# A change to a kernel

A Trainium2 kernel in raw Bass. Each change is traced through the code before it is run; then its result is given, and at the end why.

## The inputs

From the reference program:

~~~python
D_MODEL = 1024
BATCH = 1
SEQ = 512
DEPTH = 2
EPS = 1e-6
ROPE_THETA = 10000.0
NEG = -1e30
TINY = 1e-30
Q_BLOCK = 128
NSA_HEADS = 8
NSA_KV_GROUPS = 2
NSA_HEAD_DIM = 64
CMP_BLOCK = 32
CMP_STRIDE = 16
CMP_HIDDEN = 4 * NSA_HEAD_DIM
SLC_BLOCK = 64
SLC_TOPK = 16
N_LOCAL_FORCED = 2
FORCE_BONUS = 1e4
SLC_Q_BLOCK = 64
WINDOW = 512
MLA_HEADS = 8
MLA_Q_LORA = 256
MLA_KV_LORA = 128
MLA_NOPE = 64
MLA_ROPE = 32
MLA_V = 64
D_FF = 4 * D_MODEL
NSA_Q_COLS = NSA_HEADS * NSA_HEAD_DIM
NSA_KV_COLS = 2 * NSA_KV_GROUPS * NSA_HEAD_DIM
NSA_GATE_COLS = 3 * NSA_HEADS
IN_SPLITS = (NSA_Q_COLS, NSA_KV_COLS, NSA_KV_COLS, NSA_KV_COLS, NSA_GATE_COLS,
             MLA_Q_LORA, MLA_KV_LORA, MLA_ROPE, D_MODEL, D_MODEL)
IN_COLS = sum(IN_SPLITS)
kernel_name = 'hybrid_nsa_mla_gated_block'
_gather_bg = jax.vmap(jax.vmap(lambda t, i: t[i]))
_drawn_inputs = setup_inputs
def setup_inputs(seed: int = 0) -> dict:
    key = jax.random.key(seed)
    ks = jax.random.split(key, 20)
    L = DEPTH
    hd = NSA_HEAD_DIM
    def nrm(k, shape, scale):
        return jax.random.normal(k, shape, jnp.float32) * scale
    def gain(k, shape):
        return 1.0 + nrm(k, shape, 0.02)
    return {
        'x': nrm(ks[0], (BATCH, SEQ, D_MODEL), 1.0),
        'attn_norm': gain(ks[1], (L, D_MODEL)),
        'w_in': nrm(ks[2], (L, D_MODEL, IN_COLS), D_MODEL ** -0.5),
        'cmp_pe': nrm(ks[3], (L, 2, CMP_BLOCK, hd), 0.1),
        'cmp_w1': nrm(ks[4], (L, 2, CMP_BLOCK * hd, CMP_HIDDEN), (CMP_BLOCK * hd) ** -0.5),
        'cmp_w2': nrm(ks[5], (L, 2, CMP_HIDDEN, hd), CMP_HIDDEN ** -0.5),
        'nsa_w_o': nrm(ks[6], (L, NSA_Q_COLS, D_MODEL), NSA_Q_COLS ** -0.5),
        'mla_q_norm': gain(ks[7], (L, MLA_Q_LORA)),
        'mla_kv_norm': gain(ks[8], (L, MLA_KV_LORA)),
        'mla_w_uq': nrm(ks[9], (L, MLA_Q_LORA, MLA_HEADS * (MLA_NOPE + MLA_ROPE)), MLA_Q_LORA ** -0.5),
        'mla_w_ukv': nrm(ks[10], (L, MLA_KV_LORA, MLA_HEADS * (MLA_NOPE + MLA_V)), MLA_KV_LORA ** -0.5),
        'mla_w_o': nrm(ks[11], (L, MLA_HEADS * MLA_V, D_MODEL), (MLA_HEADS * MLA_V) ** -0.5),
        'w_out': nrm(ks[12], (L, D_MODEL, D_MODEL), D_MODEL ** -0.5),
        'mlp_norm': gain(ks[13], (L, D_MODEL)),
        'w_up': nrm(ks[14], (L, D_MODEL, D_FF), D_MODEL ** -0.5),
        'w_down': nrm(ks[15], (L, D_FF, D_MODEL), D_FF ** -0.5),
        'final_norm': gain(ks[16], (D_MODEL,)),
    }
def setup_inputs(seed=0):
    import zlib
    import numpy as np
    out = dict(_drawn_inputs(seed))
    spreads = {}
    factors = {'attn_norm': 8.0,
     'cmp_pe': 2.711,
     'mla_q_norm': 8.0,
     'mla_kv_norm': 8.0,
     'final_norm': 2.846}
    for name, (base, spread) in spreads.items():
        noise = np.random.default_rng([zlib.crc32(name.encode()), seed]).standard_normal(out[name].shape)
        drawn = base * np.exp(spread * noise) if base else spread * noise
        out[name] = jnp.asarray(drawn.astype(out[name].dtype))
    for name, factor in factors.items():
        out[name] = (out[name] * factor).astype(out[name].dtype)
    return out
~~~

## The kernel

This version passes the check below. Parts that the changes do not touch are left out, as marked.

~~~python
from contextlib import ExitStack
import concourse.bass as bass
from concourse import mybir
F32 = mybir.dt.float32
R32 = mybir.dt.float32r
BF16 = mybir.dt.bfloat16
ACT = mybir.ActivationFunctionType
ALU = mybir.AluOpType
AX = mybir.AxisListType
P = 128
L = 2
S = 512
D = 1024
KT = D // P
QT = S // P
HD = 64
HEADS = 8
PAIRS = HEADS // 2
N_CMP = (S - 32) // 16 + 1
NC = 32
# ... lines 21 to 32 left out
UNIT = {item: u for u, item in enumerate(UNITS)}
# ... lines 34 to 42 left out
SN = {u: n for n, u in enumerate(SMALL)}
BN = {u: b for b, u in enumerate(BIG)}
NS, NB = len(SMALL), len(BIG)
# ... lines 46 to 53 left out
NSA_JOBS = [(t, e, br, qt) for t in range(PAIRS) for e in range(2) for br in range(2) for qt in reversed(range(QT))]
MLA_JOBS = [(t, e, 0, qt) for t in range(PAIRS) for e in range(2) for qt in reversed(range(QT))]
JOBS = NSA_JOBS + MLA_JOBS
NJ, NSA_NJ = len(JOBS), len(NSA_JOBS)
# ... lines 58 to 65 left out
PROB_ROWS = [0, 1, 2, 3, 6]
PIECES = 4
FIRST_STEPS = [0, 0, 1, 1, 2, 3, 4, 5, 6, 7, 8, 9]
# ... lines 69 to 71 left out
for n in range(len(DURING) * PIECES):
    at = FIRST_STEPS[n] if n < 3 * PIECES else 11 + (n - 3 * PIECES) * 4 // 3
    FILL[at].append((DURING[n // PIECES], n % PIECES))
for item, steps in ((("MLA", 1), (65, 66, 67, 71)), (("MLA", 2), (73, 74, 75, 78)), (("WA", 0), (76, 77, 79, 80)),
                    (("MLA", 3), (81, 82, 83, 86)), (("WA", 1), (84, 85, 87, 88)), (("WA", 2), (90, 91, 93, 94)),
                    (("WA", 3), (96, 97, 98, 99))):
# ... lines 78 to 139 left out
class Chain:
    def __init__(self, eng, sem):
        self.eng, self.sem, self.n = eng, sem, 0
    def restart(self):
        self.eng.sem_clear(self.sem)
        self.n = 0
    def mark(self, ins):
        ins.then_inc(self.sem, 1)
        self.n += 1
    def wait(self):
        self.eng.wait_ge(self.sem, self.n)
def build(nc, units, units_n, params, x_in, tables, cf32, cmasks, gates_dram, out):
    ctx = ExitStack()
    with ctx:
        def sb(name, shape, dt):
            return ctx.enter_context(nc.sbuf_tensor(name, shape, dt))
        def bank(name):
            return ctx.enter_context(nc.psum_tensor(name, [P, 512], F32))
        def sem(name):
            return ctx.enter_context(nc.semaphore(name))
# ... lines 160 to 168 left out
        with nc.sbuf_tensor("narrow", [P, 2, 2, 1024], R32) as narrow:
# ... lines 170 to 174 left out
        F = sb("F", [P, 8, S], F32)
# ... lines 176 to 190 left out
        nmx = sb("nmx", [P, 4], F32)
        sums = sb("sums", [P, 4], F32)
        rsum = sb("rsum", [P, 8], F32)
        QS = area[:, 0:4096].rearrange("p (h n) -> p h n", h=HEADS)
        KN = area[:, 4096:8192].rearrange("p (g b c n) -> p b g c n", b=2, g=2, c=2)
        VN = area[:, 8192:10240].rearrange("p (t b g n) -> p t b g n", t=QT, b=2, g=2)
# ... lines 197 to 204 left out
        kcmp = area_b[:, S + PT_STEP:S + PT_STEP + 4 * NC].rearrange("p (c n) -> p c n", c=2)
        HV = area_b[:, 4352:5376].rearrange("p (c j g n) -> p c j g n", c=2, j=2, g=2)
        ident, mask01 = constf[:, 0, :], constf[:, 1, :].rearrange("p (q n) -> p q n", q=QT)
        identb, causal = constb[:, 0, :], constb[:, 1, :]
# ... lines 209 to 211 left out
        G = [bank("G0"), bank("G1")]
        SB = [bank("S0"), bank("S1")]
        TP = [bank("T0"), bank("T1")]
        O = [bank("O0"), bank("O1")]
        PS = G + TP + O
# ... lines 217 to 222 stand in the diff
        def wslot(u):
            return narrow[:, SN[u] % 2] if u in SN else wsplit[:, BN[u] % 2]
        def staged(u):
            return stage_n[:, SN[u] % 2, :] if u in SN else stage[:, BN[u] % 2, :]
        def split_begins(eng, l, u, f=0):
# ... lines 228 to 246 left out
        def b_tile(m):
            return (SB + TP)[m % 4]
        def pt_view(slot, c, qt):
            if qt < 3:
                t = PT[:, slot, c, 0:QT * PT_STEP].rearrange("p (k n) -> p k n", n=PT_STEP)
                return t[:, 0:qt + 1, qt * P:(qt + 1) * P]
            t = PT[:, slot, c, P:P + QT * PT_STEP].rearrange("p (k n) -> p k n", n=PT_STEP)
            return t[:, 0:QT, 2 * P:3 * P]
        def tp_view(i, qt):
            return TP[i][:, 0:(qt + 1) * P].rearrange("p (k n) -> p k n", n=P)
        def closes(j):
            t, e, br, qt = JOBS[j]
            if qt > 0 or (j < NSA_NJ and br == 0):
                return None
            return (0 if j < NSA_NJ else HEADS) + 2 * t + e
        def score_tile(j):
            qt = JOBS[j][3]
            n = 3 * (j // QT) + min(j % QT, 2)
            at = 2 * P if qt == 0 else 0
            return SB[n % 2][:, at:at + (qt + 1) * P]
        def o_place(n, c):
            tile, half = n // 2, slice(64 * (n % 2), 64 * (n % 2) + 64)
            return on[half, c, tile, :] if tile < 3 else xg[half, c, tile, :]
        late_gate = [E[:, 2, :], E[:, 3, :], F[:, 1, :], F[:, 2, :], F[:, 3, :], F[:, 0, :]]
        def late_gate_here(eng, l, m):
            eng.wait_ge(s_gld[m % 6], l * (32 if m % 6 < 2 else 16) + 16 * (m // 6 + 1))
        def prob(j, w):
            return F[:, PROB_ROWS[j % len(PROB_ROWS)], 0:w]
        s_const, s_init = sems("s_const", "s_init")
        s_params = sem("s_params")
        s_x = sems("s_x0", "s_x1", "s_x2", "s_x3")
        s_w = sems("s_w0", "s_w1")
        s_wn = sems("s_wn0", "s_wn1")
        s_whi, s_whin = sems("s_whi", "s_whin")
        s_wlon = sems("s_wlon0", "s_wlon1")
        s_wlo = sems("s_wlo0", "s_wlo1")
        s_wused = sem("s_wused")
        s_first = sem("s_first")
# ... lines 285 to 291 stand in the diff
        s_cosd, s_rot, s_roped = sems("s_cosd", "s_rot", "s_roped")
        s_rhi, s_rlo, s_kl = sems("s_rhi", "s_rlo", "s_kl")
        s_vhi, s_vlo = sems("s_vhi", "s_vlo")
        s_cc, s_tb, s_tbhi, s_tblo = sems("s_cc", "s_tb", "s_tbhi", "s_tblo")
        s_tgT, s_tg, s_gt = sems("s_tgT", "s_tg", "s_gt")
        s_pe1, s_swap, s_kpe = sems("s_pe1", "s_swap", "s_kpe")
        s_csq, s_cms, s_crms, s_cdiag, s_cspread = sems("s_csq", "s_cms", "s_crms", "s_cdiag", "s_cspread")
        s_cf, s_chi, s_clo = sems("s_cf", "s_chi", "s_clo")
        s_ty = sem("s_ty")
        s_gst = sems("s_gst0", "s_gst1")
        s_ald = sems("s_ald0", "s_ald1")
        s_gld = sems("s_gld0", "s_gld1", "s_gld2", "s_gld3", "s_gld4", "s_gld5")
        s_hcp, s_hsum, s_ht, s_hs = sems("s_hcp", "s_hsum", "s_ht", "s_hs")
        s_hT, s_hThi = sems("s_hT", "s_hThi")
        s_kchi = sem("s_kchi")
        s_cs, s_cmax, s_cexp, s_cw = sems("s_cs", "s_cmax", "s_cexp", "s_cw")
        s_cT, s_cThi = sems("s_cT", "s_cThi")
        s_scores, s_max, s_exp, s_rsum, s_scl = sems("s_scores", "s_max", "s_exp", "s_rsum", "s_scl")
        s_trans, s_phi, s_plo = sems("s_trans", "s_phi", "s_plo")
        s_pv = sem("s_pv")
        s_ohi, s_ofree, s_olo = sems("s_ohi", "s_ofree", "s_olo")
        s_mready, s_mhi, s_mlo = sems("s_mready", "s_mhi", "s_mlo")
        s_mab, s_mg, s_mghi, s_mglo = sems("s_mab", "s_mg", "s_mghi", "s_mglo")
        s_hsq, s_hhi, s_hlo = sems("s_hsq", "s_hhi", "s_hlo")
        s_fin, s_out = sems("s_fin", "s_out")
        s_stand = sem("s_stand")
        s_carry = sem("s_carry")
        s_dvec = sem("s_dvec")
# ... lines 320 to 358 left out
        def _(pool):
# ... lines 360 to 367 left out
            with pool.Fori(0, L) as l:
                def key_rest(br):
                    pool.wait_ge(s_rhi, l * 6 + (br + 1))
# ... lines 371 to 376 left out
                def scale(j):
                    pool.wait_ge(s_rsum, l * (NJ // 2) + (j // 2 + 1))
                    pool.sem_inc(s_stand, 1)
                    t, e, br, qt = JOBS[j]
                    p, col = prob(j, (qt + 1) * P), (1 + br) * HEADS + 2 * t + e
                    pool.tensor_scalar(p, p, rsum[:, j % 8:j % 8 + 1], gt[:, qt, col:col + 1] if j < NSA_NJ else 1.0,
                                       ALU.mult, ALU.mult).then_inc(s_scl, 1)
# ... lines 384 to 387 left out
                def store_gate(i):
                    pool.wait_ge(s_ty, l * NGATE + (i + 1))
                    pool.sem_inc(s_stand, 1)
                    pool.dma_start(gates_dram[i], Y[:, i % 2, :]).then_inc(s_gst[i % 2], 16)
                def output_rest(n, scaled):
                    half_ = slice(64 * (n % 2), 64 * (n % 2) + 64)
                    pool.wait_ge(s_scl, l * NJ + scaled)
# ... lines 395 to 398 left out
                def mla_key_rest(p, scaled):
                    pool.wait_ge(s_scl, l * NJ + scaled)
# ... lines 401 to 410 left out
                def load_gate(m):
# ... lines 412 to 416 left out
                    pool.sem_inc(s_stand, 1)
                    pool.dma_start(E[:, 2 + m % 2, :], gates_dram[m]).then_inc(s_ald[m % 2], 16)
                def load_late_gate(m):
# ... lines 420 to 422 left out
                    elif m < 6:
                        pool.wait_ge(s_plo, l * NJ + LATE_ROW[m])
                    else:
                        pool.wait_ge(s_mab, l * KT + (m - 5))
                    pool.sem_inc(s_stand, 1)
# ... lines 428 to 472 left out
        def _(act):
            def split_hi(l, u, f=0):
                split_begins(act, l, u, f)
                act.activation(wslot(u)[:, 0, :], staged(u), ACT.Copy).then_inc(s_whin if u in SN else s_whi, 1)
            def square(n, m, x_ready, gain):
# ... lines 478 to 481 left out
                act.activation(xg[:, 0, m, :], x[:, m, :], ACT.Copy, scale=gain).then_inc(s_xhi, 1)
            def root(n):
                act.wait_ge(s_ms, n + 1)
                act.activation(rc[:, 1, :], SB[1][:, 0:QT], ACT.Sqrt, scale=1.0 / D, bias=eps).then_inc(s_rms, 1)
            def spread(n):
                act.wait_ge(s_spread, n + 1)
                act.activation(rs[:, :], SB[0][:, :], ACT.Copy).then_inc(s_rs, 1)
            for i in range(4):
                act.dma_start(x[:, 2 * i:2 * i + 2, :], x_in[:, 2 * i:2 * i + 2, :]).then_inc(s_x[i], 16)
            act.wait_ge(s_eps, 1)
# ... lines 492 to 497 left out
            with act.Fori(0, L) as l:
# ... lines 499 to 508 left out
                def q_hi(t):
# ... lines 510 to 512 left out
                    act.activation(QS[64:128, 2 * t + 1, :], q[64:128], ACT.Copy, scale=NSA_SCALE).then_inc(s_rhi, 1)
                def k_hi(br):
                    act.wait_ge(s_roped, l * 7 + (2 + br))
# ... lines 516 to 520 left out
                def v_hi():
                    act.wait_ge(s_rs, l * 2 + 1)
                    act.wait_ge(s_wused, l * NU + (UNIT["V", 1] + 1 + WUSED0))
                    for tt in range(QT):
                        src = SB[tt // 2][:, 256 * (tt % 2):256 * (tt % 2) + 256].rearrange("p (a n) -> p a n", n=HD)
                        dst = VN[:, tt, :, :, 0:HD].rearrange("p b g n -> p (b g) n")
# ... lines 527 to 540 left out
                def blocks_hi(kind):
                    act.wait_ge(s_tb, l * 2 + (kind + 1))
                    act.activation(TB[:, kind, :, 0, :], tbf.rearrange("p (j n) -> p j n", j=16), ACT.Copy)\
                        .then_inc(s_tbhi, 1)
                def nsa_gates():
                    act.wait_ge(s_tgT, l + 1)
                    act.activation(gt[:, :, :], g_tile(("GT", 0))[:, 0:QT * 24].rearrange("p (q n) -> p q n", q=QT),
                                   ACT.Tanh, scale=0.5).then_inc(s_tg, 1)
                def swap_key():
                    act.wait_ge(s_pe1, l + 1)
                    act.activation(F[64:96, 6, :], kpe[96:128, :], ACT.Copy)
                    act.activation(F[96:128, 6, :], kpe[64:96, :], ACT.Copy).then_inc(s_swap, 1)
# ... lines 553 to 555 left out
                def c_root():
                    act.wait_ge(s_cms, l + 1)
                    for kind in range(2):
                        ins = act.activation(crc[:, 1, kind, :], g_tile(("CM", 0))[:, QT * kind:QT * kind + QT], ACT.Sqrt,
                                             scale=1.0 / (128 if kind else 256), bias=eps)
                    ins.then_inc(s_crms, 1)
                def c_hi(c):
                    act.wait_ge(s_cf, l * 3 + (c + 1))
# ... lines 564 to 575 stand in the diff
                    if kind == 0:
                        act.activation(HK[:, 0, :, :].rearrange("p j n -> p (j n)"), hT, ACT.Copy, scale=0.5)\
                            .then_inc(s_hThi, 1)
                    else:
                        dst = HV[:, 0, :, :, :].rearrange("p j g (r n) -> p (j g) r n", n=NC)
                        src = hT.rearrange("p (a n) -> p a n", n=NC).unsqueeze(2).broadcast_to([P, 4, 4, NC])
                        act.activation(dst, src, ACT.Copy, scale=0.5).then_inc(s_hThi, 1)
                def kc_hi():
                    act.wait_ge(s_wused, l * NU + (UNIT["W2K", 0] + 1 + WUSED0))
                    act.activation(kcmp[:, 0, :], g_tile(("W2K", 0))[:, 0:64], ACT.Copy).then_inc(s_kchi, 1)
                def vc_hi():
                    act.wait_ge(s_wused, l * NU + (UNIT["W2V", 0] + 1 + WUSED0))
                    for b in range(4):
                        rows = slice(32 * b, 32 * b + 32)
                        src = g_tile(("W2V", 0))[rows, 0:2 * HD].rearrange("p (g n) -> p g n", g=2)
                        ins = act.activation(vblk[rows, :, b, 0:HD], src, ACT.Copy)
                    ins.then_inc(s_kchi, 1)
                def compressed_exp(i):
                    act.wait_ge(s_kpe, l + 1)
                    act.wait_ge(s_cmax, l * 2 + (i + 1))
                    act.activation(E[:, 3 + i, :], F[:, 4 + i, :], ACT.Exp).then_inc(s_cexp, 1)
                def compressed_hi(gr):
                    act.wait_ge(s_cT, l * 2 + (gr + 1))
                    act.activation(pcT[:, gr, 0, :], g_tile(("WT", gr))[:, :], ACT.Copy).then_inc(s_cThi, 1)
                def probs_hi(j):
                    hp, qt = j // QT, JOBS[j][3]
                    act.wait_ge(s_trans, l * NJ + (j + 1))
                    if hp >= 2:
                        act.wait_ge(s_pv, l * NHP + (hp - 1))
                    act.activation(pt_view(hp % 2, 0, qt), tp_view(j % 2, qt), ACT.Copy).then_inc(s_phi, 1)
# ... lines 606 to 612 stand in the diff
                    act.wait_ge(s_pv, l * NHP + (j // QT + 1))
                    if n >= 2:
                        act.wait_ge(s_olo, l * NHEAD + (n - 1))
                    if n == 6:
                        act.wait_ge(s_wused, l * NU + (UNIT["GATE", NGATE - 1] + 1 + WUSED0))
                    act.activation(F[half_, 4, :], O[n % 2][64:128, :], ACT.Copy)
                    act.activation(o_place(n, 0), O[n % 2][0:64, :], ACT.Copy).then_inc(s_ohi, 1)
                def gate_tanh(i):
                    emptied(("GATE", i))
                    act.activation(Y[:, i % 2, :], Y[:, i % 2, :], ACT.Tanh, scale=0.5).then_inc(s_ty, 1)
                def mla_begin(p):
                    act.wait_ge(s_scores, l * NJ + QK_AFTER[p])
                    if p < 2:
                        for e in range(2):
                            ins = act.activation(MK[64:128, p, e, 0, :], kpe[64:128, :], ACT.Copy)
                        ins.then_inc(s_mhi, 1)
                def mla_q(p, e):
                    emptied(("MQ", p, e))
                    act.activation(MQ[:, p % 2, e, 0, :], E[:, e, :], ACT.Copy).then_inc(s_mhi, 1)
                def mla_k(p):
                    act.wait_ge(s_mready, l * 12 + (3 * p + 3))
                    for e in range(2):
                        ins = act.activation(MK[0:64, p % 2, e, 0, :], g_tile(("MK", p, 0))[64 * e:64 * e + 64, :], ACT.Copy)
# ... lines 636 to 732 left out
                for m in range(KT):
# ... lines 734 to 736 left out
                    act.activation(H[:, 0, m, :], F[:, 6 + m % 2, :], ACT.Copy).then_inc(s_mghi, 1)
# ... lines 738 to 760 left out
        def _(dve):
# ... lines 762 to 768 left out
            def norm_sum(n, m, gain):
                dve.wait_ge(s_sq, n * KT + (m + 1))
                if m > 0:
                    if m > 1:
                        dve.wait_ge(s_sqadd, n * KT + m)
                    dve.tensor_tensor(F[:, 2, :], F[:, 2, :], F[:, m % 2, :], ALU.add).then_inc(s_sqadd, 2 if m == 1 else 1)
                dve.wait_ge(s_xhi, n * KT + (m + 1))
                rest(xg[:, 1, m, :], x[:, m, :], gain, xg[:, 0, m, :]).then_inc(s_xlo, 1)
            def norm_diagonals(n):
# ... lines 778 to 781 left out
                dve.tensor_tensor(F[:, 3, :].rearrange("p (q n) -> p q n", q=QT), ident.unsqueeze(1).broadcast_to([P, QT, P]),
                                  rc[:, 0, :].unsqueeze(2).broadcast_to([P, QT, P]), ALU.mult).then_inc(s_diag, 1)
            dve.sem_inc(s_gfree, GFREE0)
            dve.memset(eps, EPS).then_inc(s_eps, 1)
# ... lines 786 to 790 left out
            dve.tensor_copy(constb[:, :, :].rearrange("p c n -> p (c n)"), F[:, 4, 0:3 * P]).then_inc(s_masks, 1)
            with dve.Fori(0, L) as l:
                def evac(tile, unit, dst):
                    dve.wait_ge(s_wused, l * NU + (UNIT[unit] + 1 + WUSED0))
                    dve.tensor_tensor(dst, g_tile(tile)[:, :], rs[:, :], ALU.mult).then_inc(s_gfree, 1)
                def own(item):
                    dve.wait_ge(s_gfree, l * NG + (TILE[item] + 1 + GFREE0))
                def q_lo(t):
# ... lines 799 to 801 left out
                    rest(QS[0:64, 2 * t + 1, :], q[64:128], NSA_SCALE, QS[64:128, 2 * t + 1, :]).then_inc(s_rlo, 1)
                def cosines(r):
# ... lines 804 to 807 left out
                    dve.tensor_tensor(F[:, 2 + r % 2, :], g_tile(ROPED[r])[:, :], cosR, ALU.mult).then_inc(s_cosd, 1)
                def rotated(r):
                    dve.wait_ge(s_rot, l * 7 + (r + 1))
                    dve.tensor_tensor(F[:, r % 2, :], F[:, r % 2, :], sinR, ALU.mult).then_inc(s_gfree, 1)
# ... lines 812 to 818 left out
                    dve.tensor_tensor(F[:, 4 + r % 2, :], F[:, 2 + r % 2, :], F[:, r % 2, :], ALU.add).then_inc(s_roped, 1)
# ... lines 820 to 844 left out
                def key_products():
                    own(("MISC", 0))
                    dve.tensor_tensor(kpe[64:128, :], E[64:128, 5, :], tabM[64:128, :], ALU.mult).then_inc(s_pe1, 1)
                def key_sum():
                    dve.wait_ge(s_swap, l + 1)
                    dve.tensor_tensor(kpe[64:128, :], kpe[64:128, :], F[64:128, 6, :], ALU.add).then_inc(s_kpe, 1)
                def nsa_gates():
                    dve.wait_ge(s_tg, l + 1)
                    dve.tensor_scalar(gt[:, :, :], gt[:, :, :], 0.5, 0.5, ALU.mult, ALU.add).then_inc(s_gfree, 1)
                def c_diagonals():
# ... lines 855 to 857 left out
                    dve.sem_inc(s_gfree, 1)
                    for kind in range(2):
                        ins = dve.tensor_tensor(csq[:, kind, :].rearrange("p (q n) -> p q n", q=QT),
                                                ident.unsqueeze(1).broadcast_to([P, QT, P]),
                                                crc[:, 0, kind, :].unsqueeze(2).broadcast_to([P, QT, P]), ALU.mult)
                    ins.then_inc(s_cdiag, 1)
                def c_norm(c):
                    dve.wait_ge(s_cspread, l * 2 + (c // 2 + 1))
                    gain = par[:, PR_QN + c:PR_QN + c + 1]
                    dve.scalar_tensor_tensor(E[:, c, :], E[:, c, :], gain, g_tile(("CB", c // 2))[:, :],
                                             ALU.mult, ALU.mult).then_inc(s_cf, 1)
                    if c > 0:
                        dve.wait_ge(s_cf, l * 3 + (c + 1))
                        dve.sem_inc(s_gfree, 1)
                def c_lo(c):
# ... lines 873 to 886 stand in the diff
                    if kind == 0:
                        ins = rest(HK[:, 1, :, :].rearrange("p j n -> p (j n)"), hT, 0.5,
                                   HK[:, 0, :, :].rearrange("p j n -> p (j n)"))
                    else:
                        hi = HV[:, 0, :, :, :].rearrange("p j g (r n) -> p (j g) r n", n=NC)
# ... lines 892 to 899 left out
                def vc_lo():
                    dve.wait_ge(s_kchi, l * 2 + 2)
                    for b in range(4):
                        rows = slice(32 * b, 32 * b + 32)
# ... lines 904 to 906 left out
                def compressed_max(i):
# ... lines 908 to 916 left out
                    dve.sem_inc(s_gfree, 1)
                def compressed_weights(i, part):
                    e4 = E[:, 3 + i, :].rearrange("p (q h n) -> p q h n", q=2, h=HEADS)
                    e3 = E[:, 3 + i, :].rearrange("p (a n) -> p a n", n=NC)
                    m4 = mask01[:, 2 * i:2 * i + 2, :].unsqueeze(2).broadcast_to([P, 2, HEADS, NC])
                    tot = small[:, 2 + i, 0:16]
                    if part == 0:
                        dve.wait_ge(s_cexp, l * 2 + (i + 1))
                        chain.mark(dve.tensor_tensor(e4, e4, m4, ALU.mult))
                    elif part == 1:
                        chain.wait()
                        chain.mark(dve.tensor_reduce(tot, e3, AX.X, ALU.add))
# ... lines 929 to 932 left out
                    else:
                        chain.wait()
                        own(("GT", 0))
                        chain.mark(dve.tensor_tensor(tot.rearrange("p (q h) -> p q h", q=2),
                                                     tot.rearrange("p (q h) -> p q h", q=2),
                                                     gt[:, 2 * i:2 * i + 2, 0:HEADS], ALU.mult))
                        chain.wait()
                        dve.tensor_tensor(e3, e3, tot.unsqueeze(2).broadcast_to([P, 16, NC]), ALU.mult).then_inc(s_cw, 1)
                def compressed_lo(gr):
                    dve.wait_ge(s_cThi, l * 2 + (gr + 1))
# ... lines 943 to 953 stand in the diff
                def probs_lo(j):
                    slot, qt = (j // QT) % 2, JOBS[j][3]
                    dve.wait_ge(s_phi, l * NJ + (j + 1))
                    dve.tensor_tensor(pt_view(slot, 1, qt), tp_view(j % 2, qt), pt_view(slot, 0, qt), ALU.subtract)\
                        .then_inc(s_plo, 1)
                def output_lo(n):
                    half_ = slice(64 * (n % 2), 64 * (n % 2) + 64)
                    dve.wait_ge(s_ohi, l * NHEAD + (n + 1))
                    dve.tensor_tensor(F[half_, 5, :], O[n % 2][0:64, :], o_place(n, 0), ALU.subtract)\
                        .then_inc(s_ofree, 1)
                    if n == NHEAD - 1:
                        dve.wait_ge(s_ofree, l * NHEAD + NHEAD)
                        dve.wait_ge(s_olo, l * NHEAD + (NHEAD - 1))
                        dve.tensor_tensor(o_place(n, 1), F[half_, 5, :], F[half_, 4, :], ALU.add).then_inc(s_olo, 1)
                def mla_rotate(p, e):
# ... lines 969 to 971 left out
                    dve.tensor_tensor(E[:, e, :], g_tile(("MQ", p, e))[:, :], tabM, ALU.mult).then_inc(s_gfree, 1)
                def gated_half(m):
# ... lines 974 to 986 left out
                    dve.scalar_tensor_tensor(half_out[m], E[:, 2 + m % 2, :], 1.0, g_tile(("A", m))[:, :], ALU.add,
                                             ALU.mult).then_inc(s_gfree, 1)
# ... lines 989 to 1011 left out
                for u, item in enumerate(PREFIX):
                    name, i = item
                    if u == 0:
                        split_lo(l, BIG[2])
                        dve.wait_ge(s_rs, l * 2 + 1)
                        dve.tensor_tensor(cosR, cosN, rs[:, :], ALU.mult)
                        dve.tensor_tensor(sinR, sinN, rs[:, :], ALU.mult).then_inc(s_tab, 1)
# ... lines 1019 to 1027 left out
                        evac(item, item, E[:, i, :])
                    if name == "MISC":
                        evac(item, item, E[:, 5, :])
                        key_products()
                    if item == ("GATE", 0):
# ... lines 1033 to 1038 stand in the diff
                        evac(item, item, Y[:, i % 2, :])
                    if 0 < u and u in BN and item not in (("GATE", FIRST_GATE - 1), ("VC", 0)):
                        split_lo(l, BIG[BN[u] + 2])
                    if name == "VC":
                        blocks(0)
# ... lines 1044 to 1068 left out
                    if item == ("GATE", 0):
                        split_lo(l, UNIT["W2K", 0])
                        q_lo(3)
                    if item == ("W1", 7):
                        hidden_sum(1)
                        hidden(1)
                    if item in (("GATE", 3), ("GATE", 4)):
# ... lines 1076 to 1081 stand in the diff
                    if i % 2 == 0 and 0 <= i - LAG_SUM < NJ:
                        sums_of(i - LAG_SUM)
                    if 0 <= i - LAG_SPLIT < NJ:
                        probs_lo(i - LAG_SPLIT)
                    if i == 0:
# ... lines 1087 to 1089 left out
                    for t in EMPTY_AT[i]:
# ... lines 1091 to 1093 left out
                        if name == "GATE":
# ... lines 1095 to 1111 left out
                for m in range(KT):
# ... lines 1113 to 1125 left out
                    dve.tensor_tensor(F[:, 6 + m % 2, :], F[:, 4 + m % 2, :], half_out[m], ALU.add).then_inc(s_mg, 1)
# ... lines 1127 to 1147 left out
                def down(f, k, splits=True):
                    dve.wait_ge(s_wused, l * NU + f * U_QUARTER + (U_MLP + KT + k + 1 + WUSED0))
                    dve.tensor_tensor(x[:, k, :], x[:, k, :], last_tile(k)[:, :], ALU.add).then_inc(s_gfree, 1)
# ... lines 1151 to 1163 left out
            for half in range(2):
                q = slice(2 * half, 2 * half + 2)
                dve.tensor_tensor(F[:, 3, 256 * half:256 * half + 256].rearrange("p (q n) -> p q n", q=2),
                                  ident.unsqueeze(1).broadcast_to([P, 2, P]),
                                  rc[:, 0, q].unsqueeze(2).broadcast_to([P, 2, P]), ALU.mult).then_inc(s_diag, 1)
# ... lines 1169 to 1175 left out
            for m in range(KT // 2):
                scaled(m, 1, slice(256, 512)).then_inc(s_fin, 1)
            for m in range(KT // 2, KT):
                scaled(m, 0, slice(0, 256))
                scaled(m, 1, slice(256, 512)).then_inc(s_fin, 1)
        @block.tensor
        def _(pe):
# ... lines 1183 to 1201 left out
            def spread(n):
                pe.wait_ge(s_diag, n + 1)
                pe.matmul(SB[0][:, :], ones[:, :], F[:, 3, :], start=True, stop=True).then_inc(s_spread, 1)
            pe.sem_inc(s_wused, WUSED0)
            with pe.Fori(0, L) as l:
# ... lines 1207 to 1216 left out
                def values_of(hf):
                    u = UNIT["V", hf]
                    unit(u)
                    for tt in range(QT):
                        dst = SB[tt // 2][:, 256 * (tt % 2):256 * (tt % 2) + 256]
                        for k in range(4):
                            a, b = rows(xg, 4 * hf + k), wtile(u, k, 256)
                            cols = slice(tt * P, (tt + 1) * P)
                            pe.matmul(dst, a(0)[:, cols], b(0), start=hf == 0 and k == 0 and tt % 2 == 0, stop=False,
                                      skip_group_check=True)
                            pe.matmul(dst, a(0)[:, cols], b(1), start=False, stop=False, skip_group_check=True)
                            ins = pe.matmul(dst, a(1)[:, cols], b(0), start=False, stop=hf == 1 and k == 3,
                                            skip_group_check=True)
                    ins.then_inc(s_wused, 1)
                def gates_T():
                    free(("GT", 0))
                    pe.wait_ge(s_pe1, l + 1)
                    pe.sem_inc(s_carry, 1)
                    for tt in range(QT):
                        ins = pe.transpose(g_tile(("GT", 0))[:, 24 * tt:24 * tt + 24], E[0:24, 5, tt * P:(tt + 1) * P],
                                           ident[0:24, 0:24])
                    ins.then_inc(s_tgT, 1)
                def hidden(i):
# ... lines 1240 to 1243 left out
                    for c in range(4):
                        j = 4 * (i % 4) + c
                        for b in range(2):
                            ins = pe.matmul(O[kind][:, 0:256], TB[:, kind, j, :, :].rearrange("p c n -> p (c n)"), wtile(u, c, 256)(b),
                                            start=j == 0 and b == 0, stop=j == 15 and b == 1)
                    ins.then_inc(s_wused, 1)
                def hidden_T(kind):
                    free(("HT", kind))
                    pe.wait_ge(s_hs, l * 2 + (kind + 1))
# ... lines 1253 to 1259 stand in the diff
                    free(("W2K", 0))
                    emptied(("HT", 0))
                    for c in range(2):
                        ins = three(g_tile(("W2K", 0))[:, 0:64], wtile(UNIT["W2K", 0], c), lambda b: HK[:, b, c, :],
                                    c == 0, c == 1)
# ... lines 1265 to 1274 left out
                def compressed_scores(i, piece):
                    dst, q2 = g_tile(("CS", i)), piece // 4
                    qt = 2 * i + q2
                    if piece == 0:
                        free(("CS", i))
                        emptied(("W2K", 0))
                        pe.wait_ge(s_masks, 1)
# ... lines 1282 to 1293 left out
                def weights_T(gr):
                    free(("WT", gr))
                    pe.wait_ge(s_cw, l * 2 + 2)
                    for qt in range(QT):
                        cols = (qt % 2) * 256 + gr * P
# ... lines 1299 to 1316 left out
                def gate(i, piece):
                    u, dst = UNIT["GATE", i], g_tile(("GATE", i))[:, :]
# ... lines 1319 to 1325 left out
                def mla(p, piece):
# ... lines 1327 to 1331 left out
                    dst = g_tile(tile_of(("MLA", p), piece))
# ... lines 1333 to 1336 left out
                    elif piece == 2:
                        three(dst[:, :], wtile(u, 4), rows(cn, 2), True, True).then_inc(s_mready, 1)
# ... lines 1339 to 1345 left out
                for item in PREFIX:
# ... lines 1347 to 1350 left out
                    elif name == "W1":
                        hidden(i)
                    elif name == "W2K":
                        compressed_keys()
                    elif name == "W2V":
                        continue
                    elif name == "GATE":
                        gate_ahead(i)
                    elif name == "KC":
# ... lines 1360 to 1363 left out
                    elif name == "VC":
# ... lines 1365 to 1368 left out
                        c_mean_squares()
                    if item == ("MISC", 0):
                        c_spread(0)
                        c_spread(1)
                    if item == ("W1", 3):
                        gates_T()
                    if item == ("GATE", 0):
                        hidden_T(0)
                def products(i, opens):
                    t, e, br, qt = JOBS[i]
                    w = (qt + 1) * P
# ... lines 1380 to 1412 stand in the diff
                        pe.wait_ge(s_plo, l * NJ + (j - 1))
                    else:
                        pe.wait_ge(s_gfree, l * NG + (LAST_T[j] + 1 + GFREE0))
                    for kt in range(JOBS[j][3] + 1):
                        ins = pe.transpose(TP[j % 2][:, kt * P:(kt + 1) * P], prob(j, S)[:, kt * P:(kt + 1) * P], ident)
                    ins.then_inc(s_trans, 1)
                def values(j):
                    t, e, br, kt = JOBS[j]
                    nsa, slot = j < NSA_NJ, (j // QT) % 2
                    n = (0 if nsa else HEADS) + 2 * t + e
                    dst = O[n % 2]
                    opens = kt == QT - 1 and br == 0
                    pe.wait_ge(s_plo, l * NJ + (j + 1))
                    if opens and n == 1:
                        emptied(("WT", 1))
                    if opens and n >= 2:
                        pe.wait_ge(s_ofree, l * NHEAD + (n - 1))
                    if opens and not nsa and e == 0:
                        emptied(("MV", t, 0))
                    if nsa and br == 1 and kt == 0:
                        gr, b = t // 2, 2 * (t % 2) + e
                        emptied(("WT", gr))
                        for c in range(2):
                            pe.matmul(dst[:, :], vblk[:, gr, b, :], pcT[:, gr, c, :], start=False, stop=False,
                                      skip_group_check=True)
                    v = VN[:, kt, br, t // 2, :] if nsa else MV[t % 2][:, kt, e, :]
                    for c in range(2):
                        ins = pe.matmul(dst[:, kt * P:S], v, PT[:, slot, c, kt * S:(kt + 1) * S - kt * P],
                                        start=opens and c == 0, stop=closes(j) is not None and c == 1,
                                        skip_group_check=True)
# ... lines 1443 to 1549 left out
            for half in range(2):
                cols = slice(256 * half, 256 * half + 256)
# ... lines 1552 to 1554 left out
                pe.matmul(SB[half][:, cols], ones[:, :], F[:, 3, cols], start=True, stop=True).then_inc(s_spread, 1)
# ... lines 1556 to 1559 left out
def _units(w):
# ... lines 1561 to 1564 left out
    for l in range(L):
        wi, w1, w2 = w["w_in"][l], w["cmp_w1"][l], w["cmp_w2"][l]
        def put(u, slab):
            dst = narrow[l * NS + SN[u]] if u in SN else slabs[l * NB + BN[u]]
# ... lines 1569 to 1584 left out
        for kind in range(2):
# ... lines 1586 to 1605 left out
def _params(w):
    import numpy as np
    cols = []
# ... lines 1609 to 1611 left out
        for kind in range(2):
            cols.append(w["cmp_pe"][l, kind].reshape(16, P).T)
    cols.append(w["final_norm"].reshape(-1, P).T)
    return np.ascontiguousarray(np.concatenate(cols, axis=1))
# ... lines 1616 to 1646 left out
    ins = {k: nc.dram_tensor(k, v.shape, mb.dt.from_np(v.dtype), kind="ExternalInput").ap() for k, v in arrays.items()}
# ... lines 1648 to 1652 left out
~~~

## The check

Each version is built for the chip and then run in the instruction-level simulator with its race detector on. The run must end, and the outputs must be finite and agree with the reference within bounds. A version can fail by a data race, a semaphore race, a deadlock, NaN or inf, wrong values, a read of memory that it has not written, or a refusal by the build. The simulator fills memory that was never written with NaN and refuses most reads of bytes that still belong to an earlier tile. The race detector takes semaphore waits and drains, with what follows from them, as order. Queue order serves between TensorE's matmuls and transposes, except in the row-tile case below; on another engine it does not order a compute instruction's write after an earlier compute instruction's read, whatever the distance. It also counts as data races, when nothing orders them, two engines on one PSUM bank and 32-partition quadrant, reads included; two matmuls from different row tiles of one tiling mode into one bank and quadrant; and two Pool instructions in which different Q7 cores both read or both write the same 16 partitions, the cores being counted from each operand's start partition. A wait on an engine's compute instruction covers its earlier compute instructions. Most reads of SBUF or PSUM bytes last written under another tensor's name are refused, padding included.

## Change 1, to the kernel above

~~~diff
--- before.py
+++ after.py
@@ -217,6 +217,8 @@
         def sems(*names):
             return [sem(n) for n in names]
         eps = small[:, 0, 16:17]
+        hid_a, hid_b = F[0:64, 6, 0:256], F[0:64, 6, 256:512]
+        maskrow = F[:, 7, :]
         tbf = E[:, 3:5, :].rearrange("p a n -> p (a n)")
         half_out = [E[:, 4, :], E[:, 5, :], Y[:, 0, :], Y[:, 1, :], rs[:, :], kpe[:, :], E[:, 0, :], E[:, 1, :]]
         final = [F[:, 4, :], F[:, 5, :], F[:, 6, :], F[:, 7, :], F[:, 0, :], F[:, 1, :], Y[:, 0, :], Y[:, 1, :]]
@@ -285,7 +287,8 @@
         s_gfree = sem("s_gfree")
         s_par = sem("s_par")
         s_sq, s_sqadd = sems("s_sq", "s_sqadd")
-        s_eps, s_masks = sems("s_eps", "s_masks")
+        s_eps, s_masks, s_maskrow = sems("s_eps", "s_masks", "s_maskrow")
+        s_mstand = sem("s_mstand")
         s_ms, s_rms, s_rec, s_diag, s_spread, s_rs = sems("s_ms", "s_rms", "s_rec", "s_diag", "s_spread", "s_rs")
         s_tab = sem("s_tab")
         s_xhi, s_xlo = sems("s_xhi", "s_xlo")
@@ -564,12 +567,10 @@
                     act.activation(cn[:, 0, c, :], E[:, c, :], ACT.Copy).then_inc(s_chi, 1)
                 def hidden_copy(kind):
                     act.wait_ge(s_wused, l * NU + (UNIT["W1", 4 * kind + 3] + 1 + WUSED0))
-                    act.activation(F[0:64, 6, 256 * kind:256 * kind + 256], O[kind][64:128, 0:256], ACT.Copy)\
-                        .then_inc(s_hcp, 1)
+                    act.activation(hid_a, O[kind][64:128, 0:256], ACT.Copy).then_inc(s_hcp, 1)
                 def hidden_tanh(kind):
-                    cols = slice(256 * kind, 256 * kind + 256)
                     act.wait_ge(s_hsum, l * 2 + (kind + 1))
-                    act.activation(F[0:64, 6, cols], F[0:64, 7, cols], ACT.Tanh, scale=0.5).then_inc(s_ht, 1)
+                    act.activation(hid_a, hid_b, ACT.Tanh, scale=0.5).then_inc(s_ht, 1)
                 def hidden_hi(kind):
                     act.wait_ge(s_hT, l * 2 + (kind + 1))
                     hT = g_tile(("HT", kind))[:, 0:128]
@@ -606,7 +607,7 @@
                 def exps(i):
                     w = (JOBS[i][3] + 1) * P
                     act.wait_ge(s_max, l * NJ + (i + 1))
-                    act.activation(prob(i, w), score_tile(i), ACT.Exp, bias=nmx[:, i % 4:i % 4 + 1],
+                    act.activation(prob(i, w), prob(i, w), ACT.Exp, bias=nmx[:, i % 4:i % 4 + 1], scale=-1.0,
                                    accum_out=sums[:, i % 4:i % 4 + 1]).then_inc(s_exp, 1)
                 def output_hi(j, n):
                     half_ = slice(64 * (n % 2), 64 * (n % 2) + 64)
@@ -873,14 +874,11 @@
                     dve.wait_ge(s_chi, l * 3 + (c + 1))
                     dve.tensor_tensor(cn[:, 1, c, :], E[:, c, :], cn[:, 0, c, :], ALU.subtract).then_inc(s_clo, 1)
                 def hidden_sum(kind):
-                    cols = slice(256 * kind, 256 * kind + 256)
                     dve.wait_ge(s_hcp, l * 2 + (kind + 1))
-                    dve.tensor_tensor(F[0:64, 7, cols], O[kind][0:64, 0:256], F[0:64, 6, cols], ALU.add).then_inc(s_hsum, 1)
+                    dve.tensor_tensor(hid_b, O[kind][0:64, 0:256], hid_a, ALU.add).then_inc(s_hsum, 1)
                 def hidden(kind):
-                    cols = slice(256 * kind, 256 * kind + 256)
                     dve.wait_ge(s_ht, l * 2 + (kind + 1))
-                    dve.scalar_tensor_tensor(F[0:64, 7, cols], F[0:64, 6, cols], 1.0, F[0:64, 7, cols], ALU.add, ALU.mult)\
-                        .then_inc(s_hs, 1)
+                    dve.scalar_tensor_tensor(hid_b, hid_a, 1.0, hid_b, ALU.add, ALU.mult).then_inc(s_hs, 1)
                 def hidden_lo(kind):
                     dve.wait_ge(s_hThi, l * 2 + (kind + 1))
                     hT = g_tile(("HT", kind))[:, 0:128]
@@ -943,11 +941,15 @@
                     dve.tensor_tensor(pcT[:, gr, 1, :], g_tile(("WT", gr))[:, :], pcT[:, gr, 0, :], ALU.subtract)\
                         .then_inc(s_gfree, 1)
                 def max_of(i):
+                    w = (JOBS[i][3] + 1) * P
                     dve.wait_ge(s_scores, l * NJ + (i + 1))
                     if JOBS[i][3] == 0:
+                        if i >= len(PROB_ROWS):
+                            dve.wait_ge(s_trans, l * NJ + (i + 1 - len(PROB_ROWS)))
                         dve.wait_ge(s_exp, l * NJ + i)
-                    dve.tensor_reduce(nmx[:, i % 4:i % 4 + 1], score_tile(i), AX.X, ALU.max, negate=True)\
-                        .then_inc(s_max, 1)
+                    dve.sem_inc(s_mstand, 1)
+                    dve.tensor_tensor_reduce(prob(i, w), score_tile(i), maskrow[:, S - w:S], -1.0, 1e38, ALU.add, ALU.min,
+                                             nmx[:, i % 4:i % 4 + 1]).then_inc(s_max, 1)
                 def sums_of(j):
                     dve.wait_ge(s_exp, l * NJ + (j + 2))
                     dve.reciprocal(rsum[:, j % 8:j % 8 + 2], sums[:, j % 4:j % 4 + 2]).then_inc(s_rsum, 1)
@@ -1033,6 +1035,9 @@
                         hidden_lo(0)
                     if item == ("GATE", 2):
                         kc_lo()
+                    if item == ("GATE", 1):
+                        dve.memset(maskrow[:, 0:S - P], 0.0)
+                        dve.tensor_copy(maskrow[:, S - P:S], causal).then_inc(s_maskrow, 1)
                     if name == "GATE":
                         if i >= 2:
                             dve.wait_ge(s_gst[i % 2], l * (16 * KT) + 16 * (i // 2))
@@ -1076,6 +1081,7 @@
                         compressed_max(i - 3)
                     for n in SMALL_AT.get(item, []):
                         split_lo(l, SMALL[n])
+                dve.wait_ge(s_maskrow, l + 1)
                 for i in range(STEPS):
                     if i < NJ:
                         max_of(i)
@@ -1253,7 +1259,7 @@
                     pe.sem_inc(s_carry, 1)
                     for c in range(2):
                         ins = pe.transpose(g_tile(("HT", kind))[:, 64 * c:64 * c + 64],
-                                           F[0:64, 7, 256 * kind + P * c:256 * kind + P * c + P], ident[0:64, 0:64])
+                                           hid_b[:, P * c:P * c + P], ident[0:64, 0:64])
                     ins.then_inc(s_hT, 1)
                 def compressed_keys():
                     unit(UNIT["W2K", 0])
@@ -1380,33 +1386,28 @@
                     dst = score_tile(i)
                     if i < NSA_NJ:
                         for c in range(2):
-                            pe.matmul(dst, QS[:, 2 * t + e, qt * P:w], KN[:, br, t // 2, c, 0:w],
-                                      start=opens and c == 0, stop=False, skip_group_check=True)
+                            ins = pe.matmul(dst, QS[:, 2 * t + e, qt * P:w], KN[:, br, t // 2, c, 0:w],
+                                            start=opens and c == 0, stop=c == 1, skip_group_check=True)
                     else:
                         a, b = lambda c: MQ[:, t % 2, e, c, qt * P:w], lambda c: MK[:, t % 2, e, c, 0:w]
                         pe.matmul(dst, a(0), b(0), start=opens, stop=False, skip_group_check=True)
                         pe.matmul(dst, a(0), b(1), start=False, stop=False, skip_group_check=True)
-                        pe.matmul(dst, a(1), b(0), start=False, stop=False, skip_group_check=True)
+                        ins = pe.matmul(dst, a(1), b(0), start=False, stop=True, skip_group_check=True)
+                    ins.then_inc(s_scores, 1)
                 def scores(i):
                     t, e, br, qt = JOBS[i]
                     if qt == 0:
                         return
                     if i % QT == 0 and i > 0:
-                        pe.wait_ge(s_exp, l * NJ + (i - 2))
+                        pe.wait_ge(s_max, l * NJ + (i - 2))
                     elif i >= 2:
-                        pe.wait_ge(s_exp, l * NJ + (i - 1))
+                        pe.wait_ge(s_max, l * NJ + (i - 1))
                     if i >= NSA_NJ and qt == QT - 1:
                         pe.wait_ge(s_mlo, l * NMLO + (MLO["MQ", t, e] + 1))
                         emptied(("MK", t, 0))
                     products(i, True)
-                    if qt > 1:
-                        pe.matmul(score_tile(i)[:, qt * P:qt * P + P], identb, causal, start=False, stop=True,
-                                  skip_group_check=True).then_inc(s_scores, 1)
-                    else:
+                    if qt == 1:
                         products(i + 1, False)
-                        bank = SB[(3 * (i // QT) + 2) % 2]
-                        pe.matmul(bank[:, P:3 * P], identb, causal.unsqueeze(1).broadcast_to([P, 2, P]), start=False,
-                                  stop=True, skip_group_check=True).then_inc(s_scores, 2)
                 def turn(j):
                     pe.wait_ge(s_scl, l * NJ + (j + 1))
                     if j >= 2:
~~~

### Trace

1. Hunks in order.
   - New views `hid_a`, `hid_b` (F row 6, partitions 0:64, two 256-column halves) and `maskrow` (F row 7).
   - New semaphores `s_maskrow` and `s_mstand`.
   - ACT `hidden_copy` and `hidden_tanh` use the shared views for both kinds.
   - ACT `exps` reads and writes `prob(i, w)` with `scale=-1.0` and no longer reads PSUM.
   - DVE `hidden_sum` and `hidden` use the shared views.
   - DVE `max_of` becomes a `tensor_tensor_reduce` that reads `score_tile(i)` and `maskrow`, and writes `prob(i, w)` and `nmx`.
   - DVE writes `maskrow` at item ("GATE", 1) and waits `s_maskrow` before the steps.
   - PE `hidden_T` reads `hid_b`.
   - PE `products` now increments `s_scores` per job. The causal matmuls go, and the score-bank waits change from `s_exp` to `s_max`.

2. Arithmetic of the new max.
   - `(score + mask) * -1.0` goes to `prob`, and the min with start 1e38 goes to `nmx`, which is minus the row maximum.
   - `exps` computes exp(-1 * prob + nmx), which is exp(score + mask - max).
   - For qt=3, w=512 and the slice is `maskrow[:, 0:512]`. For qt=0, w=128 and the slice is `maskrow[:, 384:512]`, the causal block alone.
   - The diagonal block is the last 128 columns of each width, so the mask lands correctly.

3. Operand rules. `score_tile(i)` is the only tensor input in PSUM, and `maskrow` and `prob` are in SBUF. The PSUM page of the Trainium skill allows VectorE at most one PSUM tensor input, so the operand set is legal. All operands start at partition 0.

4. Is `maskrow` written before its first read?
   - The `memset` and the `tensor_copy` of `causal` come at GATE 1, and the copy increments `s_maskrow`.
   - `dve.wait_ge(s_maskrow, l + 1)` stands before step 0 and covers both.
   - `causal` was written by DVE before the loop. DVE's later `s_diag` leads through PE's `s_spread` to ACT's `s_rs`, on which DVE waits with `l * 2 + 1`. That orders the read after the write.

5. `nmx[:, i % 4]`: is `exps(i - 4)` done before `max_of(i)` rewrites the slot, now that PE no longer waits on `s_exp`?
   - At i=4k+3 the branch `dve.wait_ge(s_exp, l * NJ + i)` covers exps up to i-1.
   - For i=4, 5 and 6 the needed counts are 1, 2 and 3. The wait at i=3 already demanded 3.
   - The slot reuse is ordered for every i.

6. `prob` rows: DVE is now their first writer, five jobs after the previous use.
   - For i=7, `s_trans` must reach 3, which means the transposes of job 2 have ended. That releases row 2 for job 7.
   - For the other qt values, the order must come from `s_scores` following an earlier `turn` on PE's in-order stream. The step lag of `turn` is among the left-out lines, so this cannot be closed from the print.

7. `hid_a` and `hid_b` are shared by both kinds.
   - `hidden_copy(1)` waits for `s_wused` of ("W1", 7), while `hidden_T(0)` is issued at PE item ("GATE", 0).
   - Whether GATE 0 stands before W1 7 in `PREFIX` is left out, as is the place of `hidden_T(1)` relative to job 4, which writes row 6. No finding rests on these.

8. Score tiles, with real numbers.
   - `score_tile` uses `n = 3 * (j // QT) + min(j % QT, 2)`.
   - Job 0 (qt=3) has n=0 and bank SB[0]. Job 1 (qt=2) has n=1 and bank SB[1].
   - Job 2 (qt=1) has n=2, bank SB[0], columns 0:256.
   - Job 3 (qt=0) also has n=2, bank SB[0], columns 256:384.
   - Jobs 2 and 3 therefore share one bank on all four quadrants.

9. Accumulation bits in that shared bank.
   - Job 2 opens with `start=True` and clears the bank's bits. Its own columns are then set.
   - Job 3 starts with `start=False` on columns whose bits are clear, so c=0 overwrites and c=1 adds. Its values are right.

10. When does DVE first read that bank? `scores(2)` on PE waits `s_max >= 1`, then runs `products(2, True)`, whose last matmul does `ins.then_inc(s_scores, 1)` and brings `s_scores` to 3. With `qt == 1` the next line is `products(3, False)`. The printed body of `products` has no wait, and neither has `scores` between the two calls. Its matmuls write SB[0] columns 256:384 and raise `s_scores` to 4.

11. DVE at step 2 runs `max_of(2)`. It waits `s_scores >= 3`, takes no further wait because qt is 1, and reads SB[0] columns 0:256.
    - A count of 3 covers only `products(2)`.
    - The two matmuls of job 3 are neither before that read nor made to wait for it.
    - TensorE writing and VectorE reading one bank and quadrant are thus unordered. Different columns do not help: the PSUM page of the Trainium skill says that disjoint columns of one bank still collide and must be guarded by bank and quadrant.

12. Did the removed code close this? Earlier neither product incremented `s_scores`. One last matmul after both did `then_inc(s_scores, 2)`, taking the count from 2 to 4 once all writes to the bank had ended. The change splits this into two increments and removes that guard. `max_of(3)` waits for 4, so only the qt=1 read is exposed.

13. The same pattern at a middle trip and the last.
    - Jobs 6 and 7 have n=5 and use SB[1]. DVE reads job 6 at count 7 while PE writes job 7.
    - In the last group, job NJ-2 is read at count NJ-1 while job NJ-1 is written.
    - The conflict repeats in every group of four and in both layers.

14. The other PE waits. `scores(4)` waits `s_max >= 2`, and it writes n=3, SB[1], last read by `max_of(1)`, which is covered. `scores(5)` waits `s_max >= 4` for SB[0], read by jobs 2 and 3, which is covered too. These waits of PE are only on earlier maxima, so no cycle shows here.

15. Weighing. The arithmetic, mask layout, operands and `nmx` reuse hold. The shared hidden buffers and the row lag stay open behind left-out lines. The unordered pair `max_of(2)` and `products(3, False)` on bank SB[0] lies wholly in printed code and is met at step 2 of layer 0. The forecast is a data race by PSUM bank conflict.

Verdict before the run: it fails with a data race (chance of passing: 4 in 100).

### Result

The version failed with a data race.

~~~text
PsumBankConflict: PSUM bank conflict (core 0): DVE READ(S0) and the earlier PE WRITE(S0) both use PSUM bank 2, partitions 0-31, and nothing orders them: the earlier instruction is PE instruction #701 and engine DVE is only synchronized with PE instructions through #699.
Prior Instruction I-6825 :  PE Matmult out=[dt.float32@S0_set+256:[[512, 128], [1, 128]]] in=[dt.float32r@area_set+4608:[[10240, 128], [1, 128]], dt.float32r@area_set:[[10240, 128], [1, 128]]] start_tensor_calc=False stop_tensor_calc=True tile_size=(128, 128) tile_position=(0, 0)  update:S[s_scores]++1
Current Instruction I-4113 : DVE TENSOR_TENSOR_REDUCE_ADD_MIN out=[dt.float32@F_set+1024:[[4096, 128], [1, 256]], dt.float32@nmx_set+2:[[4, 128], [1, 1]]] in=[dt.float32@S0_set:[[512, 128], [1, 256]], dt.float32@F_set+3840:[[4096, 128], [1, 256]], 100000000000000000000000000000000000000, -1] isa_opcode=174 verify=True op_name=TENSOR_TENSOR_REDUCE_ADD_MIN rd1_en=True subdim=0 shape=CustomDveShape.TTSS imm2=0.0 row=1 perf_max=0 stateful=False 
~~~

## Trying a fix

Steps 10 to 12 found this fault: PE's earlier write at `S0_set+256` is job 3, instruction #701, while DVE's read of S0 by `max_of(2)` is ordered only through #699. The repair must signal jobs 2 and 3 together, after their last matmul.

~~~diff
--- before.py
+++ after.py
@@ -1394,5 +1394,6 @@
                         pe.matmul(dst, a(0), b(1), start=False, stop=False, skip_group_check=True)
                         ins = pe.matmul(dst, a(1), b(0), start=False, stop=True, skip_group_check=True)
-                    ins.then_inc(s_scores, 1)
+                    if qt != 1:
+                        ins.then_inc(s_scores, 2 if qt == 0 else 1)
                 def scores(i):
                     t, e, br, qt = JOBS[i]
~~~

The count now goes from 2 to 4 after job 3's last matmul, so `max_of(2)`, waiting for 3, follows both writes. Each group of four still adds 4, and both maxima find their counts, so later waits keep their totals. The PE pair needs no maximum of its own, so no cycle arises. The remaining risk is a second race behind the first: DVE now writes the probability rows, whose reuse partly rests on left-out lags, as does the shared hidden buffer. Chance of passing: 77 in 100.

The patched version passed the check.

The passing run bears out the cause and the patch; the patched version was not run on a chip. The patch cures the fault: both maxima start after both products, as before the change. It gives up only the early start of the qt=1 maximum. "The repair must signal jobs 2 and 3 together" is too strong: `max_of` could instead wait for count `i + 2` of its layer at qt=1.

## Why change 1 failed

The deciding rule is that two engines on one PSUM bank and quadrant must be ordered even at disjoint columns; the check and the PSUM page of the Trainium skill both state it. Before the change, one causal matmul after both products carried the double increment. By that page an overlap on a chip raises `PSUM_COLLISION` and can give the reader wrong data; whether these two overlap in time there is not known.

The trace in hindsight. The forecast was right, and steps 10 and 11 decided it.

Step 4 is not shown in one place. It says that "DVE's later `s_diag`" leads back to the wait on `s_rs`, but no call of `norm_diagonals` is printed. It may stand in the left-out lines just before the copy into `constb`, so the order claimed for `causal` rested on a guess.

Step 6 says too much with "must come from `s_scores`". DVE's `probs_lo` waits on `s_phi`, which ACT raises after its wait on `s_trans`, so that wait can also order the reuse of a row, if the left-out `LAG_SPLIT` is small enough.

Steps 6 and 7 stayed open on left-out lines, and the failing run, which stopped at the bank conflict, settles neither. The patched version keeps DVE's writes to the `prob` rows and the shared `hid_a` and `hid_b`, so the check accepts both there.

To carry over. When one semaphore increment placed after two PSUM writes is split into an increment per write, check whether both writes share a bank and quadrant. If they do, an access to that bank and quadrant by another engine that waits only for the first increment is unordered with the second write, whatever the columns, unless another wait orders the two.
